# A change to a kernel

A Trainium2 kernel in Tile. Each change is traced through the code before it is run; then its result is given, and at the end why.

## The inputs

From the reference program:

~~~python
D_MODEL = 1024
BATCH = 1
SEQ = 4096
DEPTH = 1
CHUNK = 64
D_MIX = D_MODEL
D_POOL = D_MIX // 2
D_RWKV = D_MIX - D_POOL
POOL_WINDOWS = (2, 4, 8, 16)
N_POOL_GROUPS = len(POOL_WINDOWS)
POOL_GROUP = D_POOL // N_POOL_GROUPS
HEAD_SIZE = 64
N_RWKV_HEADS = D_RWKV // HEAD_SIZE
DECAY_LORA = 64
ICLR_LORA = 64
RWKV_SPLITS = (D_RWKV, DECAY_LORA, D_RWKV, D_RWKV, ICLR_LORA, D_RWKV)
D_RWKV_SEG = sum(RWKV_SPLITS)
N_IN = 2 * D_POOL + D_RWKV_SEG
NORM_EPS = 1e-6
GN_EPS = 64e-5
L2_EPS = 1e-12
kernel_name = "hybrid_pool_rwkv7_adaln_block"
_first_inputs = setup_inputs
_narrow_inputs = setup_inputs
~~~

The reference program's inputs, by name, type and shape:

~~~text
x: float32 [1, 4096, 1024]
c: float32 [1, 1024]
w_ada: float32 [1, 1024, 3072]
b_ada: float32 [1, 3072]
norm_g: float32 [1, 1024]
w_in: float32 [1, 1024, 3200]
pool_w: float32 [1, 4, 128, 128]
pool_scale: float32 [1, 512]
mu_shift: float32 [1, 2176]
w0: float32 [1, 512]
w_up: float32 [1, 64, 512]
a0: float32 [1, 512]
a_up: float32 [1, 64, 512]
k_k: float32 [1, 512]
k_a: float32 [1, 512]
r_k: float32 [1, 512]
ln_w: float32 [1, 512]
ln_b: float32 [1, 512]
w_out: float32 [1, 1024, 1024]
final_g: float32 [1024]
~~~

## The kernel

This version passes the check below. Parts that the changes do not touch are left out, as marked.

~~~python
import itertools
import math
from contextlib import ExitStack
import concourse.bass as bass
import concourse.tile as tile
from concourse import mybir
from concourse.masks import make_identity
from concourse._compat import with_exitstack
F32 = mybir.dt.float32
F32R = mybir.dt.float32r
F16 = mybir.dt.float16
I32 = mybir.dt.int32
AF = mybir.ActivationFunctionType
ALU = mybir.AluOpType
AX = mybir.AxisListType
PSUM = bass.MemoryType.PSUM
DRAM = bass.MemoryType.DRAM
P = 128
D = 1024
KT = D // P
NPAIR = 4
NH = 8
HS = 64
C = 64
NM_POOL = 8
NM_RWKV = 17
HALO = 32
NORM_EPS = 1e-6
GN_EPS = 64e-5
L2_EPS = 1e-12
EXP_HALF = math.exp(-0.5)
WINDOWS = (2, 4, 8, 16)
V_BADA = 0
V_NG = 24
V_PS = 32
V_MU = 36
V_W0 = 53
V_A0 = 57
V_KK = 61
V_KA = 65
V_RK = 69
V_LNW = 73
V_LNB = 77
NV = 81
# ... lines 45 to 60 left out
):
    nc = tc.nc
    T = x.shape[0]
# ... lines 64 to 67 left out
    NCH = TB2 // C
    NI = NCH * NH
    FS, FT, FA, FM, FB, FY, FC = 2, 5, 2, 1, 0, 1, 0
    FI = [5 + ((i + 1) * 0 // 10 - i * 0 // 10) for i in range(17)]
    PF = 0.6
    V, A, G, PE, SP = nc.vector, nc.scalar, nc.gpsimd, nc.tensor, nc.sync
    cpool = ctx.enter_context(tc.tile_pool(name="cpool", bufs=1))
    dram = ctx.enter_context(tc.tile_pool(name="dram", bufs=1, space=DRAM))
    hT_hi = dram.tile([KT, P, HALO + T], F16, tag="hhi", name="hT_hi")
    hT_lo = dram.tile([KT, P, HALO + T], F16, tag="hlo", name="hT_lo")
    wo_d = [dram.tile([KT, P, D], F32, tag=f"wo{i}", name=f"wo_d{i}") for i in range(2)]
    mixp_d = [dram.tile([P, NPAIR, TB1], F32, tag=f"mp{i}", name=f"mixp{i}") for i in range(NB1)]
    mixr_d = [dram.tile([P, NPAIR, TB1], F32, tag=f"mr{i}", name=f"mixr{i}") for i in range(NB1)]
    ident = cpool.tile([P, P], F32, name="ident")
    make_identity(nc, ident)
    nhalf = cpool.tile([P, 16], F32, name="nhalf")
    G.memset(nhalf, -0.5)
    vec = cpool.tile([P, NV], F32, name="vec")
    SP.dma_start(vec, vecs)
    up_w, up_a, up_l = (cpool.tile([P, 512], F32R, name=n) for n in ("up_w", "up_a", "up_l"))
    def pow2_scale(pool, psp, am, n, name):
        mx = pool.tile([P, 8], F32, tag="p2_mx", name=f"{name}_mx")
        for j0 in range(0, n, 4):
            m = min(4, n - j0)
            pt = psp.tile([P, 512], F32, tag="misc", name=f"{name}_t{j0}")
# ... lines 93 to 96 left out
        eb = pool.tile([P, 8], I32, tag="p2_eb", name=f"{name}_eb")
        V.tensor_scalar(eb[:, :n], mx[:, :n].bitcast(I32), 0x7F800000, None, op0=ALU.bitwise_and)
        si = cpool.tile([P, 2 * n], I32, tag=f"{name}_si", name=f"{name}_si")
# ... lines 100 to 102 left out
    def split_w(hi, lo, raw, s):
        A.activation(hi, raw, AF.Identity, bias=0.0, scale=s)
        V.scalar_tensor_tensor(lo, raw, s, hi, op0=ALU.mult, op1=ALU.subtract)
    w2stack = ExitStack()
    w2pool = w2stack.enter_context(tc.tile_pool(name="w2pool", bufs=1))
    w2_hi, w2_lo = {}, {}
    x0 = [w2pool.tile([P, TB1], F32, tag=f"w2{'hl'[k % 2]}{13 + k // 2}", name=f"x0_{k}") for k in range(KT)]
    c1 = cpool.tile([P, NM_RWKV], F32, name="c1")
    c2 = cpool.tile([P, NM_RWKV], F32, name="c2")
    with ExitStack() as ph:
        st = ph.enter_context(tc.tile_pool(name="st", bufs=8))
        w1pool = ph.enter_context(tc.tile_pool(name="w1pool", bufs=1))
        sm = ph.enter_context(tc.tile_pool(name="sm1", bufs=2))
        wk = ph.enter_context(tc.tile_pool(name="wk1", bufs=2))
        psm = ph.enter_context(tc.tile_pool(name="psm1", bufs=2, space=PSUM))
        psp = ph.enter_context(tc.tile_pool(name="psp1", bufs=5, space=PSUM))
        ones = w1pool.tile([P, P], F32, name="ones")
        G.memset(ones, 1.0)
        cb = w1pool.tile([P, D], F32, name="cb")
        crow = w1pool.tile([P, D], F32, tag="junk", name="crow")
        SP.dma_start(crow[0:1], c)
        for j in range(2):
            pt = psm.tile([P, 512], F32, tag="misc", name=f"cb{j}")
            PE.matmul(pt, ones[0:1, :], crow[0:1, j * 512 : j * 512 + 512], start=True, stop=True)
            A.copy(cb[:, j * 512 : j * 512 + 512], pt)
        mod = w1pool.tile([P, 24], F32, name="mod")
        order = list(range(8, 16)) + list(range(0, 8)) + list(range(16, 24))
        junk = w1pool.tile([P, D], F32, tag="junk", name="junk")
        def ada(j):
            wt = st.tile([P, D], F32, tag="st", name=f"wada{j}")
            SP.dma_start(wt, w_ada[j * P : (j + 1) * P, :])
            V.tensor_tensor_reduce(
                out=junk, in0=wt, in1=cb, scale=1.0, scalar=0.0,
                op0=ALU.mult, op1=ALU.add, accum_out=mod[:, j : j + 1],
            )
        w1_hi = [w1pool.tile([P, KT, P], F16, tag=f"w1h{m}", name=f"w1h{m}") for m in range(NM_POOL)]
        w1_lo = [w1pool.tile([P, KT, P], F16, tag=f"w1l{m}", name=f"w1l{m}") for m in range(NM_POOL)]
        ez = w1pool.tile([P, 4], F32, name="ez")
        eu = w1pool.tile([P, 4], F32, name="eu")
        def prep_group(raws, his, los, name):
            n = len(raws)
            am = sm.tile([P, 8], F32, tag="am", name=f"{name}_am")
            for j, r in enumerate(raws):
                V.tensor_reduce(am[:, j : j + 1], r, axis=AX.XY, op=ALU.max, apply_absolute_value=True)
            sc = pow2_scale(sm, psm, am, n, name)
            for j, r in enumerate(raws):
                split_w(his[j], los[j], r, sc[:, j : j + 1])
            return sc
        def load_x(b, j):
            xt = st.tile([P, D], F32, tag="st", name=f"xt{b}_{j}")
            SP.dma_start(xt, x[b * TB1 + j * P : b * TB1 + (j + 1) * P, :])
            return xt
        def row_scale(b, ss):
            V.tensor_scalar(ss, ss, 1.0 / D, NORM_EPS, op0=ALU.mult, op1=ALU.add)
            rs = sm.tile([P, 4], F32, tag="rs", name=f"rs{b}")
            G.tensor_tensor(rs, ss, nhalf[:, :4], op=ALU.pow)
            pr = psm.tile([P, 512], F32, tag="misc", name=f"pr{b}")
            for j in range(4):
                PE.transpose(pr[:, j * P : (j + 1) * P], rs[:, j : j + 1].to_broadcast([P, P]), ident)
            rb = wk.tile([P, 512], F32, tag="rb", name=f"rb{b}")
            A.copy(rb, pr)
            return rb
        def rms(b, xs):
            ss = sm.tile([P, 4], F32, tag="ss", name=f"ss{b}")
            for j in range(4):
                xt = xs[j]
                A.activation(xt, xt, AF.Square, accum_out=ss[:, j : j + 1])
            return row_scale(b, ss)
        def hidden(b, rb, k):
            t0 = b * TB1
            hi = wk.tile([P, 512], F16, tag="hi", name=f"hi{b}_{k}", bufs=11)
            lo = wk.tile([P, 512], F16, tag="lo", name=f"lo{b}_{k}", bufs=11)
# ... lines 175 to 180 left out
            else:
                xk = wk.tile([P, 512], F32, tag="xk", name=f"xk{b}_{k}", bufs=5)
# ... lines 183 to 190 left out
        def load_z(q):
            zr[q] = []
            for g in (2 * q, 2 * q + 1):
                raw = st.tile([P, KT, P], F32, tag="st", name=f"wz{g}")
                SP.dma_start(raw, w_in[4 + g])
                zr[q].append(raw)
        def prep_z(q):
            a = 4 + 2 * q
            sc = prep_group(zr[q], w1_hi[a : a + 2], w1_lo[a : a + 2], f"scz{q}")
            V.tensor_scalar_mul(ez[:, 2 * q : 2 * q + 2], sc[:, 2:4], 0.5)
        def scale_z(q):
            V.tensor_scalar_mul(ez[:, 2 * q : 2 * q + 2], ez[:, 2 * q : 2 * q + 2], i_h)
        def load_u(q):
            ur[q] = []
            for g in (2 * q, 2 * q + 1):
                wu = st.tile([P, D], F32, tag="st", name=f"wuT{g}")
                SP.dma_start(wu, w_uT[g])
                ur[q].append(wu)
        def prep_u(q):
            raws = []
            for g in (2 * q, 2 * q + 1):
                wu = ur[q][g - 2 * q]
                raw = st.tile([P, KT, P], F32, tag="st", name=f"wu{g}")
                for k2 in range(2):
                    pt = psm.tile([P, 512], F32, tag="misc", name=f"wup{g}_{k2}")
# ... lines 216 to 223 left out
        def scale_u(q):
            e = eu[:, 2 * q : 2 * q + 2]
            V.tensor_scalar_mul(e, e, i_h)
            V.tensor_mul(e, e, ez[:, 2 * q : 2 * q + 2])
        def load_x0(k):
            SP.dma_start(x0[k], xT[k * P : (k + 1) * P, 0:TB1])
            sq = wk.tile([P, TB1], F32, tag="tz", name=f"sq{k}", bufs=4)
            A.activation(sq, x0[k], AF.Square)
            if k == 0:
                pm.append(psm.tile([P, TB1], F32, tag="misc", name="pm"))
            PE.matmul(pm[0], ones, sq, start=(k == 0), stop=(k == KT - 1))
        def rms0():
            sb = wk.tile([P, TB1], F32, tag="tz", name="sb", bufs=4)
            A.copy(sb, pm[0])
            pt = psm.tile([P, 512], F32, tag="misc", name="sbt")
            for j in range(4):
                PE.transpose(pt[:, j * P : (j + 1) * P], sb[:, j * P : (j + 1) * P], ident)
            ss = sm.tile([P, 4], F32, tag="ss", name="ss0")
            V.tensor_copy(ss, pt.rearrange("p (j m) -> p j m", j=4)[:, :, 0])
            rb = row_scale(0, ss)
            pm.append(rb)
        pw = w1pool.tile([P, 4, P], F32, name="pw")
        def load_pw():
            SP.dma_start(pw, pool_w)
        shift_s = w1pool.tile([P, KT], F32, name="shift_s")
        gs_s = w1pool.tile([P, KT], F32, name="gs_s")
        hb = w1pool.tile([P, 2], F32, name="hb")
        def gain():
            V.tensor_add(mod[:, 8:16], mod[:, 8:16], vec[:, V_BADA + 8 : V_BADA + 16])
            V.scalar_tensor_tensor(gs_s, mod[:, 8:16], 1.0, vec[:, V_NG : V_NG + 8], op0=ALU.add, op1=ALU.mult)
            V.tensor_reduce(hb[:, 0:1], gs_s, axis=AX.X, op=ALU.max, apply_absolute_value=True)
# ... lines 255 to 290 left out
        def prep_w2(g):
            ms = [0, 1, 2, 3, 4] if g == 0 else list(range(4 * g + 1, 4 * g + 5))
            rs = []
            for m in ms:
                raw = st.tile([P, KT, P], F32, tag="st", name=f"w2raw{m}")
                SP.dma_start(raw, w_in[NM_POOL + m])
                rs.append(raw)
                w2_hi[m] = w2pool.tile([P, KT, P], F16, tag=f"w2h{m}", name=f"w2h{m}")
                w2_lo[m] = w2pool.tile([P, KT, P], F16, tag=f"w2l{m}", name=f"w2l{m}")
# ... lines 300 to 302 left out
            iw = sm.tile([P, 5], F32, tag="iw", name=f"iw{g}")
# ... lines 304 to 307 left out
        def prep_gate():
            for j in order[16:]:
                ada(j)
            V.tensor_add(mod[:, 16:24], mod[:, 16:24], vec[:, V_BADA + 16 : V_BADA + 24])
            grow = gate["row"] = w1pool.tile([P, D], F32, tag="junk", name="grow")
            for k2 in range(2):
                pt = psm.tile([P, 512], F32, tag="misc", name=f"gr{k2}")
                for j in range(4):
                    col = 16 + 4 * k2 + j
                    PE.transpose(pt[:, j * P : (j + 1) * P], mod[:, col : col + 1].to_broadcast([P, P]), ident)
                A.copy(grow[:, 512 * k2 : 512 * k2 + 512], pt)
        def prep_wo(k):
            wt = st.tile([P, D], F32, tag="st", name=f"wo{k}")
            SP.dma_start(wt, w_out[k])
            V.tensor_mul(wt, wt, gate["row"])
            hi = st.tile([P, D], F32R, tag="st", name=f"woh{k}")
            A.copy(hi, wt)
            SP.dma_start(wo_d[0][k], hi.bitcast(F32))
            lo = st.tile([P, D], F32R, tag="st", name=f"wol{k}")
            V.tensor_sub(lo, wt, hi.bitcast(F32))
            SP.dma_start(wo_d[1][k], lo.bitcast(F32))
        zh = w1pool.tile([P, KT, HALO], F16, name="zh")
# ... lines 330 to 332 left out
        rc = w1pool.tile([P, 16], F32, name="rc")
        for t in range(16):
            G.memset(rc[:, t : t + 1], 1.0 / (t + 1))
        rcg = w1pool.tile([P, 4, 16], F32, name="rcg")
        for g, win in enumerate(WINDOWS):
            V.tensor_scalar_max(rcg[:, g, :], rc, 1.0 / win)
        halo = w1pool.tile([P, 4, 16], F32, name="halo")
        G.memset(halo, 0.0)
        def proj(b, hs, ms):
            pps = [psp.tile([P, 512], F32, tag="pp", name=f"pp{b}_{m}") for m in ms]
            for k, (hi, lo) in enumerate(hs):
                for m, pp in zip(ms, pps):
                    PE.matmul(pp, w1_hi[m][:, k, :], hi, start=(k == 0), stop=False)
                    PE.matmul(pp, w1_hi[m][:, k, :], lo, start=False, stop=False)
                    PE.matmul(pp, w1_lo[m][:, k, :], hi, start=False, stop=(k == KT - 1))
            return pps
        def gated(b, g, pz):
            tz = wk.tile([P, 512], F32, tag="tz", name=f"tz{b}_{g}", bufs=4)
            A.activation(tz, pz, AF.Tanh, bias=0.0, scale=ez[:, g : g + 1])
            V.scalar_tensor_tensor(tz, tz, 1.0, pz, op0=ALU.add, op1=ALU.mult)
            return tz
        def pooled(b, g, pu, tz):
            win = WINDOWS[g]
            up = wk.tile([P, 528], F32, tag="up", name=f"up{b}_{g}")
# ... lines 357 to 360 left out
            while sh < win:
                nlo = 16 - (win - 2 * sh) if 2 * sh < win else 16
                nx = wk.tile([P, 528], F32, tag=f"sum{sh % 3}", name=f"sum{b}_{g}_{sh}", bufs=1)
                V.tensor_add(nx[:, nlo:528], cur[:, nlo:528], cur[:, nlo - sh : 528 - sh])
                cur, sh = nx, 2 * sh
            df = wk.tile([P, 512], F32, tag="df", name=f"df{b}_{g}")
# ... lines 367 to 372 left out
        def side(b):
            todo = [(lambda q=q: prep_w2(q)) for q in range(4)] + [prep_gate]
            todo += [(lambda k=k: (prep_wo(k), prep_wo(k + 1), prep_wo(k + 2), prep_wo(k + 3))) for k in (0, 4)]
            for f in todo[max(b - 1, 0) : b] if b < NB1 - 1 else todo[max(b - 1, 0) :]:
                f()
        def prep_lora():
            lora = st.tile([P, 512], F32, tag="st", name="lora")
            SP.dma_start(lora, lora_up)
            for o in (0, 64):
                A.copy(up_w[o : o + 64], lora[0:64])
                A.copy(up_a[o : o + 64], lora[64:128])
            V.tensor_sub(up_l[0:64], lora[0:64], up_w[0:64].bitcast(F32))
            V.tensor_sub(up_l[64:128], lora[64:128], up_a[64:128].bitcast(F32))
        NA = 3
        for b in range(NB1):
            if b == 0:
# ... lines 389 to 393 left out
                pooled(b, 0, pu, tzs[0])
            else:
                pz, pu = proj(b, hs, (4, 0))
                pooled(b, 0, pu, gated(b, 0, pz))
# ... lines 398 to 400 left out
            for g in range(1, 4):
                if b == 0:
                    tz = tzs[g]
                else:
                    (pz,) = proj(b, hs, (4 + g,))
                    tz = gated(b, g, pz)
                if g == 2 and b + 1 < NB1:
                    rb = rms(b + 1, [load_x(b + 1, j) for j in range(4)])
                if g == 3 and b + 1 < NB1:
                    nh = [hidden(b + 1, rb, k) for k in range(NA)]
                (pu,) = proj(b, hs, (g,))
# ... lines 412 to 414 left out
    with ExitStack() as ph:
        k2c = ph.enter_context(tc.tile_pool(name="k2c", bufs=1))
        hp = ph.enter_context(tc.tile_pool(name="hp", bufs=3))
        wk = ph.enter_context(tc.tile_pool(name="wk2", bufs=1))
        sm = ph.enter_context(tc.tile_pool(name="sm2", bufs=2))
        blk = ph.enter_context(tc.tile_pool(name="blk", bufs=1))
        ps_pj = ph.enter_context(tc.tile_pool(name="ps_pj", bufs=3, space=PSUM))
        ps_sc = ph.enter_context(tc.tile_pool(name="ps_sc", bufs=2, space=PSUM))
        ps_x = ph.enter_context(tc.tile_pool(name="ps_x", bufs=2, space=PSUM))
        ps_s = ph.enter_context(tc.tile_pool(name="ps_s", bufs=1, space=PSUM))
        bones = k2c.tile([P, P], F32R, name="bones")
        cmat = k2c.tile([P, P], F32, name="cmat")
        G.memset(cmat, 0.0)
        G.memset(cmat[0:64, 0:64], 1.0)
        G.memset(cmat[64:128, 64:128], 1.0)
        A.copy(bones, cmat)
        V.scalar_tensor_tensor(cmat, cmat, -1.0 / HS, ident, op0=ALU.mult, op1=ALU.add)
        hsel = k2c.tile([P, 32], F32, name="hsel")
        G.memset(hsel, 0.0)
        G.memset(hsel[0:64, 0:1], 1.0)
        G.memset(hsel[64:128, 1:2], 1.0)
        ssb = k2c.tile([P, TB2], F32, name="ssb")
        mask = k2c.tile([P, P], F32, name="mask")
        G.memset(mask, 1.0)
        for pb in range(2):
            for fb in range(2):
                mv = mask[64 * pb : 64 * pb + 64, 64 * fb : 64 * fb + 64]
                G.affine_select(
                    out=mv, in_=mv, pattern=[[1, 64]],
                    compare_op=ALU.is_gt if fb == 0 else ALU.is_ge,
                    fill=0.0, base=0, channel_multiplier=-1,
                )
        rst = k2c.tile([P, TB2], F32, name="rst")
        G.memset(rst, 1.0)
        for j in range(NCH):
            G.memset(rst[:, j * C : j * C + 1], 0.0)
        pv = k2c.tile([P, 9, 4], F32, name="pv")
# ... lines 452 to 458 left out
        NPT = 2
        Ppad = [k2c.tile([P, NCH, C + 1], F32, name=f"Ppad{j}") for j in range(NPT)]
        for t_ in Ppad:
            G.memset(t_[:, :, 0:1], 1.0)
        zw = k2c.tile([P, 64], F32, name="zw")
        G.memset(zw, 0.0)
        one = k2c.tile([P, 1], F32, name="one")
        G.memset(one, 1.0)
        S = k2c.tile([P, NPAIR, P], F32, name="S")
        G.memset(S, 0.0)
        cexp = -EXP_HALF * 0.5
        def front(b, f):
# ... lines 471 to 473 left out
            for q in range(2):
                for hx, tag, src in ((hh, "hh", hT_hi), (hl, "hl", hT_lo)):
                    ht = hp.tile([P, 4, TB2 + 1], F16, tag=tag, name=f"{tag}{b}_{q}")
                    SP.dma_start(ht, src[4 * q : 4 * q + 4, :, a0_:a1_].rearrange("k p t -> p k t"))
                    hx += [ht[:, k, :] for k in range(4)]
            def seg(m, name, bufs=1):
                pp = ps_pj.tile([P, TB2 + 1], F32, tag="pj", name=f"pj{b}_{m}")
                for k in range(KT):
                    if k:
                        yield
                    PE.matmul(pp, w2_hi[m][:, k, :], hh[k], start=(k == 0), stop=False)
                    PE.matmul(pp, w2_hi[m][:, k, :], hl[k], start=False, stop=False)
                    PE.matmul(pp, w2_lo[m][:, k, :], hh[k], start=False, stop=(k == KT - 1))
                sg = wk.tile([P, TB2], F32, tag=name, name=f"{name}{b}_{m}", bufs=bufs)
                A.activation(sg, pp[:, 1:], AF.Identity, bias=0.0, scale=c1[:, m : m + 1])
                V.scalar_tensor_tensor(sg, pp[:, :TB2], c2[:, m : m + 1], sg, op0=ALU.mult, op1=ALU.add)
                return sg
            AR = blk.tile([P, NPAIR, NCH, 2, C], F32, tag="AR", name=f"AR{b}", bufs=2)
            bon = blk.tile([P, NPAIR, TB2], F32, tag="bon", name=f"bon{b}", bufs=2)
            szt = blk.tile([P, NPAIR, TB2], F32, tag="szt", name=f"szt{b}", bufs=2)
            pc = blk.tile([P, NPAIR, NCH], F32, tag="pc", name=f"pc{b}", bufs=2)
            UV = blk.tile([P, NCH, 512], F32, tag="UV", name=f"UV{b}", bufs=2)
            f.update(AR=AR, bon=bon, szt=szt, pc=pc, UV=UV)
            lo = yield from seg(0, "ta")
            A.activation(lo[0:64], lo[0:64], AF.Tanh)
            xw = wk.tile([P, TB2], F32R, tag="xw", name=f"xw{b}")
            xi = wk.tile([P, TB2], F32R, tag="xi", name=f"xi{b}")
            A.copy(xw[0:64], lo[0:64])
            V.tensor_sub(xw[64:128], lo[0:64], xw[0:64].bitcast(F32))
            A.copy(xi[64:128], lo[64:128])
            V.tensor_sub(xi[0:64], lo[64:128], xi[64:128].bitcast(F32))
            yield
            c3 = lambda t_: t_.rearrange("q (c t) -> q c t", c=NCH)
            late = None
            sqs = []
            for p in range(NPAIR):
                kS = yield from seg(1 + 4 * p, "kS")
                sq = wk.tile([P, TB2], F32, tag=f"sq{p}", name=f"sq{b}_{p}")
                sqs.append(sq)
                A.activation(sq, kS, AF.Square, scale=vec[:, V_KK + p : V_KK + p + 1])
                if late is not None:
                    late()
                yield
                rS = yield from seg(2 + 4 * p, "rS")
                pl = ps_pj.tile([P, TB2], F32, tag="pj", name=f"pl{b}_{p}")
                ps_ = slice(p * P, (p + 1) * P)
                PE.matmul(pl, up_w[:, ps_], xw, start=True, stop=False)
                PE.matmul(pl, up_l[0:64, ps_], xw[0:64], start=False, stop=True)
                tw = wk.tile([P, TB2], F32, tag="tw", name=f"tw{b}_{p}")
                A.activation(tw, pl, AF.Tanh, bias=pv[:, HW0, p : p + 1], scale=0.5)
                A.activation(tw, tw, AF.Identity, bias=one, scale=1.0)
                L = wk.tile([P, TB2], F32, tag="L", name=f"L{b}_{p}")
# ... lines 526 to 528 left out
                Pi = wk.tile([P, TB2], F32, tag="Pi", name=f"Pi{b}_{p}")
                A.activation(Pi, L, AF.Exp, bias=0.0, scale=-cexp)
                yield
                vS = yield from seg(3 + 4 * p, "vS", bufs=2)
                if p == 0:
                    BK = f["BK"] = blk.tile([P, NPAIR, NCH, 2, C], F32, tag="BK", name=f"BK{b}")
                pa = ps_pj.tile([P, TB2], F32, tag="pj", name=f"pa{b}_{p}")
                PE.matmul(pa, up_a[:, ps_], xi, start=True, stop=False)
                PE.matmul(pa, up_l[64:128, ps_], xi[64:128], start=False, stop=True)
                ta = wk.tile([P, TB2], F32, tag="ta", name=f"ta{b}_{p}")
                A.activation(ta, pa, AF.Tanh, bias=pv[:, HA0, p : p + 1], scale=0.5)
                tb = wk.tile([P, TB2], F32, tag="L", name=f"tb{b}_{p}")
                V.scalar_tensor_tensor(tb, ta, 1.0, kS, op0=ALU.add, op1=ALU.mult)
                A.activation(ta, ta, AF.Identity, bias=pv[:, OKA, p : p + 1], scale=pv[:, HKA, p : p + 1])
                V.scalar_tensor_tensor(AR[:, p, :, 0, :], c3(kS), vec[:, V_KK + p : V_KK + p + 1], Pp[:, :, 0:C], op0=ALU.mult, op1=ALU.mult)
                V.scalar_tensor_tensor(BK[:, p, :, 0, :], c3(tb), pv[:, NKK, p : p + 1], c3(Pi), op0=ALU.mult, op1=ALU.mult)
                V.tensor_mul(ta, ta, kS)
                V.tensor_mul(BK[:, p, :, 1, :], c3(ta), c3(Pi))
                V.tensor_mul(AR[:, p, :, 1, :], c3(rS), Pp[:, :, 1:])
                G.tensor_copy(pc[:, p, :], Pp[:, :, C])
                V.scalar_tensor_tensor(rS, rS, pv[:, HRK, p : p + 1], ta, op0=ALU.mult, op1=ALU.mult)
                rh = wk.tile([P, TB2], F32R, tag="tw", name=f"rh{b}_{p}")
                A.copy(rh, rS)
                rl = wk.tile([P, TB2], F32R, tag="ta", name=f"rl{b}_{p}")
                V.tensor_sub(rl, rS, rh.bitcast(F32))
                yield
                zS = yield from seg(4 + 4 * p, "zS")
                tz = wk.tile([P, TB2], F32, tag="L", name=f"tz{b}_{p}")
                A.activation(tz, zS, AF.Tanh, bias=0.0, scale=0.5)
                V.scalar_tensor_tensor(szt[:, p, :], tz, 1.0, zS, op0=ALU.add, op1=ALU.mult)
                vps = ps_pj.tile([P, 4, P], F32, tag="pj", name=f"vps{b}_{p}")
                for j in range(2):
                    PE.matmul(vps[:, j, :], vS[:, j * P : (j + 1) * P], cmat, start=True, stop=True)
                if p == NPAIR - 1:
                    for q in range(NPAIR):
                        PE.matmul(vps[32 * q : 32 * q + 32, 2:4, :], hsel, sqs[q].rearrange("q (j t) -> q j t", j=2), start=True, stop=True)
                    A.copy(ssb.rearrange("q (j t) -> q j t", j=2), vps[:, 2:4, :])
                for j in range(2):
                    A.copy(
                        UV[64:128].rearrange("q (c j) e -> q c j e", j=2)[:, :, j, p * P : (p + 1) * P],
                        vps[64 * j : 64 * j + 64, 0:2],
                    )
                def late(p=p, rh=rh, rl=rl, vS=vS):
                    pb = ps_pj.tile([P, TB2], F32, tag="pj", name=f"pb{b}_{p}")
                    PE.matmul(pb, bones, rh, start=True, stop=False)
                    PE.matmul(pb, bones, rl, start=False, stop=True)
                    V.tensor_mul(bon[:, p, :], pb, vS)
                if p < NPAIR - 1:
                    yield
            f["late"] = late
            yield
        def scores(b, f, fill):
            AR, BK = f["AR"], f["BK"]
            d2 = sm.tile([64, NI], F32, tag="d2", name=f"d2_{b}")
            d2T = sm.tile([P, 32], F32, tag="d2T", name=f"d2T{b}")
            sc = blk.tile([P, NI, P], F32, tag="sc", name=f"sc{b}")
            BT = blk.tile([P, NCH, 512], F32, tag="BT", name=f"BT{b}")
            for ch in range(NCH):
                pts = [pool.tile([P, 512], F32, tag=tg, name=f"scp{b}_{ch}_{tg}") for pool, tg in ((ps_sc, "sc"), (ps_x, "px"))]
                for j in range(4):
                    for hq in range(2):
                        o = 64 * hq
                        PE.matmul(
                            pts[hq][:, j * P : (j + 1) * P],
                            BK[o : o + 64, j, ch].rearrange("q a t -> q (a t)"),
                            AR[o : o + 64, j, ch].rearrange("q a t -> q (a t)"),
                            start=True, stop=True,
                        )
                for hq in range(2):
                    V.tensor_mul(
                        sc[:, ch * NH : (ch + 1) * NH, :].rearrange("q (j h) t -> q j h t", h=2)[:, :, hq],
                        pts[hq].rearrange("q (j t) -> q j t", j=4),
                        mask.unsqueeze(1).to_broadcast([P, 4, P]),
                    )
                fill(2 * FS)
                if ch == 1:
                    pt = ps_sc.tile([P, 512], F32, tag="sc", name=f"d2p{b}")
                    for c_ in range(NCH):
                        PE.transpose(pt[:64, c_ * P : (c_ + 1) * P], ssb[:, c_ * C : (c_ + 1) * C], ident)
                    V.tensor_scalar_max(
                        d2.rearrange("q (c p h) -> q c p h", c=NCH, h=2),
                        pt[:64].rearrange("q (c p e) -> q c p e", c=NCH, e=32)[:, :, :, 0:2], L2_EPS * L2_EPS,
                    )
                    V.reciprocal(d2, d2)
                    for g in range(2):
                        V.transpose(d2T[64 * g : 64 * g + 64], d2)
                if ch == 0:
                    f["late"]()
                pt = ps_sc.tile([P, 512], F32, tag="sc", name=f"btp{b}_{ch}")
                for p in range(NPAIR):
                    bc = sm.tile([P, P], F32, tag="bc", name=f"bc{b}_{ch}_{p}", bufs=4)
                    A.activation(bc, BK[:, p, ch].rearrange("q a t -> q (a t)"), AF.Identity, bias=0.0, scale=f["pc"][:, p, ch : ch + 1])
                    PE.transpose(pt[:, p * P : (p + 1) * P], bc, ident)
                A.copy(BT[:, ch, :], pt)
                fill(FS)
                if ch % 2 == 0:
                    run(gns[0], 1)
            f["sc"], f["BT"], f["d2T"] = sc, BT, d2T
        def inverse(b, f, fill):
            fi = iter(FI)
            sc, d2T = f["sc"], f["d2T"]
            MT = f["UV"][0:64].rearrange("q c (h t) -> q (c h) t", h=NH)
            for kb in range(2):
                o = 32 * kb
                A.copy(MT[o : o + 32, :, 0:32], sc[o : o + 32, :, o : o + 32])
            fill(next(fi))
            Ab = blk.tile([P, 32, 32], F32, tag="Ab", name=f"Ab{b}")
            W = blk.tile([P, 16, 32], F32, tag="W", name=f"W{b}")
            V.transpose(Ab[0:64], MT[:, :, 0:32].rearrange("s i t -> s t i"))
            V.tensor_mul(Ab[0:64], Ab[0:64], d2T[0:64].unsqueeze(2).to_broadcast([64, 32, 32]))
            A.copy(Ab[64:128], Ab[0:64])
            for g in range(2):
                A.copy(W[64 * g : 64 * g + 64], Ab[64 * g : 64 * g + 64].rearrange("q (t g) s -> q t g s", g=2)[:, :, g, :])
            for k in range(30, 0, -1):
                r0 = (k + 1) // 2
                n = 16 - r0
                tmp = blk.tile([P, 16, 32], F32, tag="Wt", name=f"Wt{b}_{k}")
# ... lines 646 to 651 left out
                if k % 2 == 0:
                    fill(next(fi))
            Wf = W.rearrange("q t c -> q (t c)")
            for kb in range(2):
# ... lines 656 to 659 left out
            V.tensor_mul(W, W, d2T.unsqueeze(1).to_broadcast([P, 16, 32]))
            fill(next(fi))
            for g in range(2):
                V.transpose(MT[:, :, 0:32].rearrange("c i (t g) -> c g t i", g=2)[:, g], W[64 * g : 64 * g + 64])
            A.copy(MT[32:64, :, 32:64], MT[32:64, :, 0:32])
            G.memset(MT[32:64, :, 0:32], 0.0)
            fill(FT)
            MQ = blk.tile([P, NI, 32], F32, tag="Ab", name=f"MQ{b}")
            V.transpose(MQ[0:32], MT[0:32, :, 0:32])
            fill(FT)
            pt = ps_sc.tile([P, 512], F32, tag="sc", name=f"qp{b}")
            for j in range(8):
                for q in range(4):
                    i = 8 * q + j
                    PE.matmul(pt[32 * q : 32 * q + 32, j * 32 : (j + 1) * 32], sc[0:32, i, 32:64], MQ[0:32, i, :], start=True, stop=True)
            for q in range(4):
                A.copy(MQ[32:64, 8 * q : 8 * q + 8, :], pt[32 * q : 32 * q + 32, 0:256].rearrange("t (i c) -> t i c", c=32))
            fill(FT)
            pt = ps_sc.tile([P, 512], F32, tag="sc", name=f"m21p{b}")
            for j in range(8):
                for q in range(4):
                    i = 8 * q + j
                    PE.matmul(pt[32 * q : 32 * q + 32, j * 32 : (j + 1) * 32], MQ[32:64, i, :], MT[32:64, i, 32:64], start=True, stop=True)
            for q in range(4):
                A.copy(MT[0:32, 8 * q : 8 * q + 8, 32:64], pt[32 * q : 32 * q + 32, 0:256].rearrange("c (i t) -> c i t", t=32))
        def chain(b, f, fill):
            AR, UV, sc, BT, pc = f["AR"], f["UV"], f["sc"], f["BT"], f["pc"]
            MT = UV[0:64].rearrange("q c (h t) -> q (c h) t", h=NH)
            for ch in range(NCH):
                pxs, xas = [], []
                psn = ps_s.tile([P, NPAIR, HS], F32, tag="psn", name=f"psn{b}_{ch}")
                if ch % 2 == 0:
                    y = blk.tile([P, 512], F32, tag="y", name=f"y{b}_{ch}", bufs=3)
                for g in range(2):
                    px = ps_x.tile([P, 512], F32, tag="px", name=f"px{b}_{ch}_{g}")
                    pxs.append(px)
                    PE.matmul(px[64:128, 511:512], zw, zw[:, 0:1], start=True, stop=True, skip_group_check=True)
                    for j in range(4):
                        h = 4 * g + j
                        PE.matmul(
                            px[0:64, j * HS : (j + 1) * HS], sc[64:128, ch * NH + h, 0:64],
                            UV[64:128, ch, h * HS : (h + 1) * HS], start=(j == 0), stop=False, skip_group_check=True,
                        )
                    for q in range(2):
                        PE.matmul(
                            px[:, q * P : (q + 1) * P], AR[:, 2 * g + q, ch].rearrange("q a t -> q (a t)"),
                            S[:, 2 * g + q, :], start=False, stop=(q == 1), skip_group_check=True,
                        )
                    xa = blk.tile([64, 256], F32, tag=("W", "Wt")[g], name=f"xa{b}_{ch}_{g}")
                    A.copy(xa, px[0:64, 0:256])
                    xas.append(xa)
                fill(FA)
                for g in range(2):
                    px, xa = pxs[g], xas[g]
                    if g:
                        fill(FM)
                    for j in range(4):
                        o, c = 64 * (j % 2), 256 + HS * (j // 2)
                        PE.matmul(
                            px[o : o + 64, c : c + HS], MT[:, ch * NH + 4 * g + j, :],
                            xa[:, j * HS : (j + 1) * HS], start=(j % 2 == 0), stop=True, skip_group_check=True,
                        )
                    for hf in range(2):
                        A.copy(
                            UV[0:64, ch, 256 * g : 256 * g + 256].rearrange("q (j f e) -> q j f e", f=2, e=HS)[:, :, hf],
                            px[64 * hf : 64 * hf + 64, 256:384].rearrange("q (j e) -> q j e", e=HS),
                        )
                run(gns[0], 1)
                for p in range(NPAIR):
                    A.activation(S[:, p, :], S[:, p, :], AF.Identity, bias=0.0, scale=pc[:, p, ch : ch + 1])
                fill(FB)
                for h in range(NH):
                    o, e = 64 * (h % 2), slice(h * HS, (h + 1) * HS)
                    PE.matmul(psn[o : o + 64, h // 2, :], BT[:, ch, e], UV[:, ch, e], start=True, stop=True)
                for hf in range(2):
                    o = 64 * hf
                    sv = S[o : o + 64, :, o : o + 64]
                    V.tensor_add(sv, psn[o : o + 64], sv)
                for g in range(2):
                    px = pxs[g]
                    if g:
                        fill(FY)
                    for j in range(4):
                        h = 4 * g + j
                        PE.matmul(
                            px[64:128, j * HS : (j + 1) * HS], sc[:, ch * NH + h, 64:128],
                            UV[:, ch, h * HS : (h + 1) * HS], start=False, stop=True, skip_group_check=True,
                        )
                    A.copy(y[64 * (ch % 2) : 64 * (ch % 2) + 64, 256 * g : 256 * g + 256], px[64:128, 0:256])
                run(gns[0])
                if ch % 2 == 1:
                    gns[0] = gn(b, f, ch // 2, y)
                    run(gns[0], 1)
                fill(FC)
        def gn(b, f, j, y):
            bon, szt = f["bon"], f["szt"]
            ysq = blk.tile([P, 512], F32, tag="y", name=f"ysq{b}_{j}", bufs=3)
            A.activation(ysq, y, AF.Square)
            var = sm.tile([P, NH], F32, tag="var", name=f"var{b}_{j}")
            V.tensor_reduce(var, ysq.rearrange("q (h j) -> q h j", h=NH), axis=AX.X, op=ALU.add)
            V.tensor_scalar(var, var, 1.0 / HS, GN_EPS, op0=ALU.mult, op1=ALU.add)
            rstd = sm.tile([P, NH], F32, tag="rstd", name=f"rstd{b}_{j}")
            G.tensor_tensor(rstd, var, nhalf[:, :NH], op=ALU.pow)
            yield
            V.tensor_mul(
                y.rearrange("q (h j) -> q h j", h=NH), y.rearrange("q (h j) -> q h j", h=NH),
                rstd.unsqueeze(2).to_broadcast([P, NH, HS]),
            )
            yield
            gn_out(b, f, j, y)
        def gn_out(b, f, j, y):
            bon, szt = f["bon"], f["szt"]
            pt = ps_sc.tile([P, 512], F32, tag="sc", name=f"ytp{b}_{j}")
            mx = blk.tile([P, NPAIR, P], F32, tag="y", name=f"mx{b}_{j}", bufs=3)
            for p in range(NPAIR):
                PE.transpose(pt[:, p * P : (p + 1) * P], y[:, p * P : (p + 1) * P], ident)
            for p in range(NPAIR):
                A.activation(mx[:, p, :], pt[:, p * P : (p + 1) * P], AF.Identity, bias=pv[:, HLB, p : p + 1], scale=pv[:, HLW, p : p + 1])
            V.tensor_add(mx, mx, bon[:, :, j * P : (j + 1) * P])
            V.tensor_mul(mx, mx, szt[:, :, j * P : (j + 1) * P])
            t0 = b * TB2 + j * P
            SP.dma_start(mixr_d[t0 // TB1][:, :, t0 % TB1 : t0 % TB1 + P], mx)
        wo = [[[None, None] for _ in range(KT)] for _ in range(2)] + [[]]
        def load_wo():
            i = 0
            for k in range(KT):
                for part in range(2):
                    for n in range(2):
                        tg = f"w2{'hl'[i % 2]}{i // 2}"
                        wt = w2pool.tile([P, 512], F32R, tag=tg, name=f"wo{part}_{k}_{n}")
# ... lines 790 to 792 left out
            for n in range(2):
                fg = w2pool.tile([P, 512], F32, tag=f"w2{'hl'[n]}{NM_RWKV - 1}", name=f"fg{n}")
                SP.dma_start(fg, final_g[:, 512 * n : 512 * n + 512].to_broadcast([P, 512]))
                wo[2].append(fg)
        def run(g, n=100000):
            for _ in range(n):
                if next(g, run) is run:
                    return
        def project(b):
            bd, o = b * TB2 // TB1, b * TB2 % TB1
            if b % 2 == 0:
                mh = blk.tile([P, KT, TB2], F32R, tag="AR", name=f"mh{b}", bufs=2)
                ml = blk.tile([P, KT, TB2], F32R, tag="UV", name=f"ml{b}", bufs=2)
            else:
                mh = blk.tile([P, KT, TB2], F32R, tag="BK", name=f"mh{b}")
                ml = [wk.tile([P, TB2], F32R, tag=n, name=f"ml{b}_{n}") for n in ("kS", "rS", "zS", "sq0", "tw", "ta", "L", "Pi")]
            for q, src in enumerate((mixp_d, mixr_d)):
                ks = slice(4 * q, 4 * q + 4)
                mk = blk.tile([P, 4, TB2], F32, tag=("bon", "szt")[q], name=f"mk{b}_{q}", bufs=2)
                SP.dma_start(mk, src[bd][:, :, o : o + TB2])
                A.copy(mh[:, ks, :], mk)
                if b % 2 == 0:
                    V.tensor_sub(ml[:, ks, :], mk, mh[:, ks, :].bitcast(F32))
                else:
                    for k in range(4 * q, 4 * q + 4):
                        V.tensor_sub(ml[k], mk[:, k - 4 * q], mh[:, k, :].bitcast(F32))
            for j in range(TB2 // P):
                t0 = b * TB2 + j * P
                xt = [hp.tile([P, 512], F32, tag=("hh", "hl")[n], name=f"x3_{b}_{j}_{n}") for n in range(2)]
                ss = sm.tile([P, 2], F32, tag="ss3", name=f"ss3_{b}_{j}")
                ts_ = slice(j * P, (j + 1) * P)
                for n in range(2):
                    ns = slice(512 * n, 512 * n + 512)
                    SP.dma_start(xt[n], x[t0 : t0 + P, ns])
                    po = ps_pj.tile([P, 512], F32, tag="pj", name=f"po{b}_{j}_{n}")
                    for k in range(KT):
                        PE.matmul(po, mh[:, k, ts_], wo[0][k][n], start=(k == 0), stop=False)
                        PE.matmul(po, mh[:, k, ts_], wo[1][k][n], start=False, stop=False)
                        PE.matmul(po, (ml[:, k] if b % 2 == 0 else ml[k])[:, ts_], wo[0][k][n], start=False, stop=(k == KT - 1))
                        yield
                    V.tensor_add(xt[n], po, xt[n])
                    sq = blk.tile([P, 512], F32, tag="Ab", name=f"sq3_{b}_{j}_{n}")
                    A.activation(sq, xt[n], AF.Square, accum_out=ss[:, n : n + 1])
                rs = sm.tile([P, 1], F32, tag="rs3", name=f"rs3_{b}_{j}")
# ... lines 837 to 862 left out
_INS = ["x", "xT", "c", "w_ada", "vecs", "w_in", "w_uT", "pool_w", "lora_up", "w_out", "final_g"]
# ... lines 864 to 878 left out
    tiles = [np.arange(m * P, (m + 1) * P) for m in range(NM_POOL)] + [base + o for o in order]
# ... lines 880 to 899 left out
def kernel(**inputs):
# ... lines 901 to 906 left out
    T = laid["x"].shape[0]
    nc = _bacc.Bacc("TRN2", target_bir_lowering=False, num_devices=1)
    arrays, args = {}, []
    for name in _INS:
        a = _np.ascontiguousarray(laid[name])
        arrays[f"in_{name}_dram"] = a
        args.append(nc.dram_tensor(f"in_{name}_dram", a.shape, _mybir.dt.from_np(a.dtype), kind="ExternalInput").ap())
    args.append(nc.dram_tensor("out_0_dram", (T, D), F32, kind="ExternalOutput").ap())
# ... lines 915 to 919 left out
~~~

## The check

Each version is built for the chip and then run in the instruction-level simulator with its race detector on. The run must end, and the outputs must be finite and agree with the reference within bounds. A version can fail by a data race, a semaphore race, a deadlock, NaN or inf, wrong values, a read of memory that it has not written, or a refusal by the build. The simulator fills memory that was never written with NaN and refuses most reads of bytes that still belong to an earlier tile. Tile gives a tile its slot at its first write; tiles of one tag take their slots in the order in which the code first writes them, while other ready work may be reordered; a deadlock over slots is found when the kernel is built.

## Change 1, to the kernel above

~~~diff
--- before.py
+++ after.py
@@ -67,8 +67,8 @@
     NB2 = T // TB2
     NCH = TB2 // C
     NI = NCH * NH
-    FS, FT, FA, FM, FB, FY, FC = 2, 5, 2, 1, 0, 1, 0
-    FI = [5 + ((i + 1) * 0 // 10 - i * 0 // 10) for i in range(17)]
+    FS, FT, FA, FB, FY = 2, 5, 2, 2, 2
+    FI = [5 - i % 2 for i in range(17)]
     PF = 0.6
     V, A, G, PE, SP = nc.vector, nc.scalar, nc.gpsimd, nc.tensor, nc.sync
     cpool = ctx.enter_context(tc.tile_pool(name="cpool", bufs=1))
@@ -460,11 +460,9 @@
         Ppad = [k2c.tile([P, NCH, C + 1], F32, name=f"Ppad{j}") for j in range(NPT)]
         for t_ in Ppad:
             G.memset(t_[:, :, 0:1], 1.0)
-        zw = k2c.tile([P, 64], F32, name="zw")
-        G.memset(zw, 0.0)
         one = k2c.tile([P, 1], F32, name="one")
         G.memset(one, 1.0)
-        S = k2c.tile([P, NPAIR, P], F32, name="S")
+        S = k2c.tile([P, NPAIR, HS], F32, name="S")
         G.memset(S, 0.0)
         cexp = -EXP_HALF * 0.5
         def front(b, f):
@@ -600,7 +598,7 @@
                         pts[hq].rearrange("q (j t) -> q j t", j=4),
                         mask.unsqueeze(1).to_broadcast([P, 4, P]),
                     )
-                fill(2 * FS)
+                fill(FS + 1)
                 if ch == 1:
                     pt = ps_sc.tile([P, 512], F32, tag="sc", name=f"d2p{b}")
                     for c_ in range(NCH):
@@ -667,6 +665,8 @@
             MQ = blk.tile([P, NI, 32], F32, tag="Ab", name=f"MQ{b}")
             V.transpose(MQ[0:32], MT[0:32, :, 0:32])
             fill(FT)
+            f["px"] = [ps_x.tile([P, 512], F32, tag="px", name=f"px{b}_{hf}") for hf in range(2)]
+            run(lead(b, f, 0))
             pt = ps_sc.tile([P, 512], F32, tag="sc", name=f"qp{b}")
             for j in range(8):
                 for q in range(4):
@@ -682,75 +682,81 @@
                     PE.matmul(pt[32 * q : 32 * q + 32, j * 32 : (j + 1) * 32], MQ[32:64, i, :], MT[32:64, i, 32:64], start=True, stop=True)
             for q in range(4):
                 A.copy(MT[0:32, 8 * q : 8 * q + 8, 32:64], pt[32 * q : 32 * q + 32, 0:256].rearrange("c (i t) -> c i t", t=32))
+        def lead(b, f, ch):
+            UV, sc, (pe, po) = f["UV"], f["sc"], f["px"]
+            par = 256 * (ch % 2)
+            for p in range(NPAIR):
+                for hf, px in ((0, pe), (1, po)):
+                    h, o = 2 * p + hf, 64 * hf
+                    PE.matmul(
+                        px[o : o + 64, par + p * HS : par + (p + 1) * HS], sc[64:128, ch * NH + h, 0:64],
+                        UV[64:128, ch, h * HS : (h + 1) * HS], start=(p == 0), stop=False, skip_group_check=True,
+                    )
+                yield
         def chain(b, f, fill):
             AR, UV, sc, BT, pc = f["AR"], f["UV"], f["sc"], f["BT"], f["pc"]
             MT = UV[0:64].rearrange("q c (h t) -> q (c h) t", h=NH)
+            pe, po = f["px"]
+            uo = 4 * HS
             for ch in range(NCH):
-                pxs, xas = [], []
-                psn = ps_s.tile([P, NPAIR, HS], F32, tag="psn", name=f"psn{b}_{ch}")
+                par = 256 * (ch % 2)
+                psn = ps_s.tile([P, 512], F32, tag="psn", name=f"psn{b}_{ch}")
                 if ch % 2 == 0:
                     y = blk.tile([P, 512], F32, tag="y", name=f"y{b}_{ch}", bufs=3)
-                for g in range(2):
-                    px = ps_x.tile([P, 512], F32, tag="px", name=f"px{b}_{ch}_{g}")
-                    pxs.append(px)
-                    PE.matmul(px[64:128, 511:512], zw, zw[:, 0:1], start=True, stop=True, skip_group_check=True)
-                    for j in range(4):
-                        h = 4 * g + j
-                        PE.matmul(
-                            px[0:64, j * HS : (j + 1) * HS], sc[64:128, ch * NH + h, 0:64],
-                            UV[64:128, ch, h * HS : (h + 1) * HS], start=(j == 0), stop=False, skip_group_check=True,
-                        )
-                    for q in range(2):
-                        PE.matmul(
-                            px[:, q * P : (q + 1) * P], AR[:, 2 * g + q, ch].rearrange("q a t -> q (a t)"),
-                            S[:, 2 * g + q, :], start=False, stop=(q == 1), skip_group_check=True,
-                        )
-                    xa = blk.tile([64, 256], F32, tag=("W", "Wt")[g], name=f"xa{b}_{ch}_{g}")
-                    A.copy(xa, px[0:64, 0:256])
+                yv = y[64 * (ch % 2) : 64 * (ch % 2) + 64].rearrange("q (j f e) -> q j f e", f=2, e=HS)
+                uv = UV[0:64, ch, :].rearrange("q (j f e) -> q j f e", f=2, e=HS)
+                for p in range(NPAIR):
+                    cs = slice(par + p * HS, par + (p + 1) * HS)
+                    for ar in range(2):
+                        for hf, px in ((0, pe), (1, po)):
+                            o, ro = 64 * hf, 64 * (hf ^ ar)
+                            PE.matmul(
+                                px[ro : ro + 64, cs], AR[o : o + 64, p, ch, ar, :], S[o : o + 64, p, :],
+                                start=(p == 0 and ar == 1), stop=(ar == 0), skip_group_check=True,
+                            )
+                xas = []
+                for hf, px in ((0, pe), (1, po)):
+                    xa = blk.tile([64, 256], F32, tag=("W", "Wt")[hf], name=f"xa{b}_{ch}_{hf}")
+                    A.copy(xa, px[64 * hf : 64 * hf + 64, par : par + 256])
                     xas.append(xa)
                 fill(FA)
-                for g in range(2):
-                    px, xa = pxs[g], xas[g]
-                    if g:
-                        fill(FM)
-                    for j in range(4):
-                        o, c = 64 * (j % 2), 256 + HS * (j // 2)
+                nl = lead(b, f, ch + 1) if ch + 1 < NCH else iter(())
+                for p in range(NPAIR):
+                    for hf in range(2):
                         PE.matmul(
-                            px[o : o + 64, c : c + HS], MT[:, ch * NH + 4 * g + j, :],
-                            xa[:, j * HS : (j + 1) * HS], start=(j % 2 == 0), stop=True, skip_group_check=True,
+                            psn[64 * hf : 64 * hf + 64, uo + p * HS : uo + (p + 1) * HS],
+                            MT[:, ch * NH + 2 * p + hf, :], xas[hf][:, p * HS : (p + 1) * HS],
+                            start=True, stop=True, skip_group_check=True,
                         )
-                    for hf in range(2):
-                        A.copy(
-                            UV[0:64, ch, 256 * g : 256 * g + 256].rearrange("q (j f e) -> q j f e", f=2, e=HS)[:, :, hf],
-                            px[64 * hf : 64 * hf + 64, 256:384].rearrange("q (j e) -> q j e", e=HS),
-                        )
+                    run(nl, 1)
+                for hf in range(2):
+                    A.copy(uv[:, :, hf], psn[64 * hf : 64 * hf + 64, uo:].rearrange("q (j e) -> q j e", e=HS))
                 run(gns[0], 1)
                 for p in range(NPAIR):
                     A.activation(S[:, p, :], S[:, p, :], AF.Identity, bias=0.0, scale=pc[:, p, ch : ch + 1])
                 fill(FB)
                 for h in range(NH):
                     o, e = 64 * (h % 2), slice(h * HS, (h + 1) * HS)
-                    PE.matmul(psn[o : o + 64, h // 2, :], BT[:, ch, e], UV[:, ch, e], start=True, stop=True)
-                for hf in range(2):
-                    o = 64 * hf
-                    sv = S[o : o + 64, :, o : o + 64]
-                    V.tensor_add(sv, psn[o : o + 64], sv)
-                for g in range(2):
-                    px = pxs[g]
-                    if g:
-                        fill(FY)
-                    for j in range(4):
-                        h = 4 * g + j
-                        PE.matmul(
-                            px[64:128, j * HS : (j + 1) * HS], sc[:, ch * NH + h, 64:128],
-                            UV[:, ch, h * HS : (h + 1) * HS], start=False, stop=True, skip_group_check=True,
-                        )
-                    A.copy(y[64 * (ch % 2) : 64 * (ch % 2) + 64, 256 * g : 256 * g + 256], px[64:128, 0:256])
+                    PE.matmul(
+                        psn[o : o + 64, (h // 2) * HS : (h // 2 + 1) * HS], BT[:, ch, e], UV[:, ch, e],
+                        start=True, stop=True, skip_group_check=True,
+                    )
+                V.tensor_add(S, psn[:, 0:uo].rearrange("q (j e) -> q j e", e=HS), S)
+                for h in range(NH):
+                    hf, o = h % 2, 64 * (1 - h % 2)
+                    PE.matmul(
+                        (pe, po)[hf][o : o + 64, par + (h // 2) * HS : par + (h // 2 + 1) * HS],
+                        sc[:, ch * NH + h, 64:128], UV[:, ch, h * HS : (h + 1) * HS],
+                        start=False, stop=True, skip_group_check=True,
+                    )
+                for hf, px in ((0, pe), (1, po)):
+                    o = 64 * (1 - hf)
+                    A.copy(yv[:, :, hf], px[o : o + 64, par : par + 256].rearrange("q (j e) -> q j e", e=HS))
                 run(gns[0])
                 if ch % 2 == 1:
                     gns[0] = gn(b, f, ch // 2, y)
                     run(gns[0], 1)
-                fill(FC)
+                fill(FY)
         def gn(b, f, j, y):
             bon, szt = f["bon"], f["szt"]
             ysq = blk.tile([P, 512], F32, tag="y", name=f"ysq{b}_{j}", bufs=3)
~~~

### Trace

1. The diff, hunk by hunk.
- Hunk 1: fill constants; `FM` and `FC` go, `FB` and `FY` become 2, `FI` alternates 5, 4 over 17 entries.
- Hunk 2: `zw` removed; `S` shrinks from `[P, 4, 128]` (block-diagonal) to `[P, 4, 64]`.
- Hunk 3: `fill(2 * FS)` becomes `fill(FS + 1)` in `scores`.
- Hunk 4: `inverse` allocates two `px` tiles (pool `ps_x`, tag "px", bufs=2) and runs `lead(b, f, 0)`.
- Hunk 5: new `lead`; `chain` rewritten. `pe` and `po` live for the whole block, columns `par` = 0 or 256. `psn` grows to a full bank (`ps_s`, bufs=1). `xa` keeps tags W and Wt.

2. Removed names. `FM`, `FC` and `zw` appear in printed code only inside the replaced `chain`. Parts of `front`, `inverse` and `project` and the driver are left out. `inverse` prints two `next(fi)` calls plus 15 for even k from 30 to 2, total 17, equal to the length of `FI`.

3. Slots of tag "px". Can the two slots deadlock? `scores(b)` uses `pts[1]` on this tag, and its last reader is the mask `V.tensor_mul`. `pe` and `po` are first written in `lead(b, f, 0)`, after those reads. They are released after the last `yv` copy of `chain(b)`. `fill` appears to drive `front`, which uses `ps_pj`; `gn_out` uses `ps_sc`. The next `scores` needs a "px" slot only after `chain(b)`, as it did before when `chain` held both slots per chunk. PSUM stays 3+2+2+1 = 8 banks, since `psn` was already padded to a bank. No cycle shows.

4. What `lead` reads. `sc[64:128, ..., 0:64]` is written by the mask multiply in `scores`. `UV[64:128]` is written by the `A.copy` from `vps` in `front`. `inverse` writes only `UV[0:64]` as `MT`. Both inputs exist before `lead(b, f, 0)`. Head h = 2p+hf goes to `pe[0:64]` (even) or `po[64:128]` (odd), columns par+64p.

5. Layout of `S`. Old: head 2p at rows 0:64, columns 0:64; head 2p+1 at rows 64:128, columns 64:128. New: `S[o:o+64, p, :]` holds head 2p+hf. The update writes `psn[o:o+64, (h//2)*64...]` with o = 64*(h%2), and `V.tensor_add(S, psn[:, 0:uo]..., S)` matches [128, 4, 64] with one PSUM input. All 256 columns are written on both halves. The decay `pc[:, p, ch]` is per partition and scales the same rows as before. The mapping holds.

6. Written-bits in `pe`, chunk 0. The Trainium skill, "PSUM — Partial Sum Buffer", states that a start matmul clears the bits over the whole bank on the quadrants it writes only, and that a non-start matmul overwrites where the bit is clear.
- `lead` p=0, start: clears `pe` quadrants 0-1, writes columns 0:64. p=1..3 overwrite 64:256 and set bits.
- `chain` ar=0, hf=0: ro = 0, `start=(p == 0 and ar == 1)` is False, adds A·S onto the lead value.
- p=0, ar=1, hf=0: ro = 64, start: clears `pe` quadrants 2-3 only. p=1..3 overwrite there.
- `po` is the mirror: lead and ar=0 on 64:128, ar=1 on 0:64.
The start of the R part leaves the X bits alone.

7. Does `lead(ch+1)` break an open group? Its start at p=0 clears `pe[0:64]` and `po[64:128]` bits across the bank. The X group of chunk ch ended before the `xa` copies, and only bits are cleared. The open Y group sits on `pe[64:128]` and `po[0:64]`. The final matmuls use hf = h%2, o = 64*(1-h%2): even heads add to `pe[64:128]`, odd to `po[0:64]`, where ar=1 set the bits. ch=1: par = 256, lead wrote 256:512, ar=1 start clears the Y quadrants after chunk 0's adds were issued; the matmuls complete in program order by the same page. ch=2 reuses columns 0:256, in the X halves last read by the `xa` copies and in the Y halves by the `yv` copies of ch=0. ch=3: `nl` is empty. `run(nl, 1)` four times executes all four p bodies, each ending in `yield`. The accumulation is intact on every trip.

8. Row tiles in one bank. The same page warns that TensorE writes from different row tiles of one tiling mode collide in one bank × quadrant.
- `pe[0:64]`: lead uses rows 64:128, ar=0 uses rows 0:64, both K=64, M=64. This is the suspicion.
- For ch≥1 the order on TensorE is lead p=3, then eight `BT` matmuls, eight Y matmuls, then ar=0. The `BT` matmuls read `UV[:, ch, e]`, written by the `uv` copies, which wait on the `psn` matmuls. They use all 128 rows, and so do the Y matmuls, which write `pe` and `po` themselves. The ar=0 matmul also waits on `V.tensor_add(S, ...)`, which waits on the `BT` matmuls, issued after the lead.
- For ch=0 the `qp` and `m21p` matmuls, with ScalarE copies between them, stand after the lead in code order.
- The reverse pair: ar=0 into `pe[0:64]`, then lead(ch+1) into `pe`. The `xa` copy on ScalarE reads that bank after the ar matmuls, and Tile orders the later TensorE write of the bank behind it.
- `po`: lead, ar=0 and ar=1 all use rows 64:128. `pe` ar=0 and ar=1 both use rows 0:64. Neighbouring hf=0 and hf=1 matmuls from different rows go to different banks.
- `MT` matmuls (rows 0:64) into `psn` interleave with lead (rows 64:128) into `pe` and `po`: different banks.
The pair is separated by engine-crossing waits for ch≥1, and less tightly for ch=0, where `S` of a block may be ready late or early.

9. `psn`. `MT` results go to columns 256:512, each start and stop, both halves, fully written before the `uv` copies read `psn[.., uo:]`. `xa` is at partitions 0:64, as is `MT`. The `uv` copies overwrite `UV[0:64, ch]`, which is `MT` of this chunk. All eight `MT` matmuls come first in code, and Tile tracks that write after read. `uv[:, :, hf]` puts head 2j+hf at columns (2j+hf)*64. The `BT` matmuls write columns 0:256 after those copies through `UV`.

10. Order of `S` and output. The ar matmuls read `S` before the decay activation, as in the old code. `yv[:, :, hf]` takes `px[64*(1-hf):...]`, the Y rows of step 7, and fills all 512 columns of its half of `y`. The next chunk's ar matmuls into the same banks are serialized behind these ScalarE reads by Tile. Operands: `AR[o:o+64, p, ch, ar, :]` and `S[o:o+64]` start at the same partition, all fp32, outputs start at 0 or 64.

11. Weighing. No fault is certain. The values trace through, bits are right, slots and banks do not grow. The riskiest new access is the ar=0 matmul into `pe[0:64]` from rows 0:64 after lead from rows 64:128; `V.tensor_add(S, psn[:, 0:uo]..., S)` closes it for later chunks, and the dependent matmuls of `inverse` stand between for chunk 0. Shifted fill counts only move `front` and `project` work. The forecast is a pass, with a bank conflict at chunk 0 the residual risk.

Verdict before the run: it passes the check (chance of passing: 72 in 100).

### Result

The version failed with a data race.

~~~text
PsumBankConflict: PSUM bank conflict (core 0): PE WRITE(px15_0_24035) and the earlier PE WRITE(px15_0_24035) both use PSUM bank 5, partitions 0-31, and nothing orders them: the earlier instruction is PE instruction #21612 and engine PE is only synchronized with PE instructions through #21597. PSUM collision: two Tensor Engine matmuls from different row tiles (stationary operands at SBUF partitions 64 and 0, tiling mode 64x64) write the same PSUM bank quadrant (partitions 0-63 and 0-63) without ordering. The PE array runs different row tiles of one tiling mode concurrently; on trn2 this is NRT error 1004 (PSUM_COLLISION) at 4 or more fp32 columns per matmul and silently wrong sums at 1-2 columns.
Prior Instruction I-24043 :  PE Matmult out=[dt.float32@px15_0_24035_set+192:[[512, 64], [1, 64]]] in=[dt.float32@UV15_22200_set+131456:[[2048, 64], [1, 64]], dt.float32@sc15_23515_set+262912:[[4096, 64], [1, 64]]] start_tensor_calc=False stop_tensor_calc=False tile_size=(64, 64) tile_position=(64, 0) 
Current Instruction I-24130 :  PE Matmult out=[dt.float32@px15_0_24035_set:[[512, 64], [1, 64]]] in=[dt.float32@S_3688_set:[[256, 64], [1, 64]], dt.float32@AR15_22196_set:[[2048, 64], [1, 64]]] start_tensor_calc=False stop_tensor_calc=True tile_size=(64, 64) tile_position=(0, 0) 
~~~

## Trying a fix

Step 8's chunk-0 suspicion: I-24043 (#21612) is the lead write at `px15_0_24035_set+192`, rows 64; I-24130 is the ar=0 write, rows 0. PE is synchronized only through #21597, and ar=0 needs no `inverse` result. A ScalarE read must separate them.

~~~diff
--- before.py
+++ after.py
@@ -668,4 +668,6 @@
             f["px"] = [ps_x.tile([P, 512], F32, tag="px", name=f"px{b}_{hf}") for hf in range(2)]
             run(lead(b, f, 0))
+            xl = blk.tile([64, 256], F32, tag="Wt", name=f"xl{b}")
+            A.copy(xl, f["px"][0][0:64, 0:256])
             pt = ps_sc.tile([P, 512], F32, tag="sc", name=f"qp{b}")
             for j in range(8):
@@ -691,5 +693,5 @@
                     PE.matmul(
                         px[o : o + 64, par + p * HS : par + (p + 1) * HS], sc[64:128, ch * NH + h, 0:64],
-                        UV[64:128, ch, h * HS : (h + 1) * HS], start=(p == 0), stop=False, skip_group_check=True,
+                        UV[64:128, ch, h * HS : (h + 1) * HS], start=(p == 0), stop=True, skip_group_check=True,
                     )
                 yield
~~~

The copy waits for all four lead writes to `pe`, and every ar=0 write overlaps the range it reads, so each must wait for it. Later chunks keep the chain through `V.tensor_add`. Tag Wt gains no space: `xl` falls between the last `tmp` and `xa`. `stop=True` changes no accumulation. The remaining risk is that the simulator objects to this partial-sum read, or a later-chunk conflict that this one hid; a pass is likely. Chance of passing: 83 in 100.

The patched version passed the check.

The run confirms that a ScalarE read of `pe[0:64, 0:256]` after the lead removes the reported conflict; the patched version was not run on a chip. The patch cures the fault by a real wait. It gives up chunk 0's freedom to start the ar=0 matmuls straight after the lead and adds a copy nobody reads. The try said that every ar=0 write overlaps the range the copy reads. That holds only for the four into `pe[0:64]`; the four into `po[64:128]` do not, and they need no such wait, because they use rows 64:128 as the lead does. Nor must the separation be a ScalarE read: any wait that follows the lead's completion would do. `stop=True` was not tested alone. For later chunks the lead's place ahead of the `BT` matmuls remains issue order.

## Why change 1 failed

The rule that decides the case stands in the message and in the Trainium skill, "PSUM — Partial Sum Buffer": different row tiles of one tiling mode may not write one bank quadrant unordered.

In the kernel before the change the `AR` matmul that followed used all 128 rows, another tiling mode, and the `MT` matmuls into that bank waited on the `xa` copy.

On a chip (not run), overlapping 64-column writes raise error 1004.

The trace in hindsight. Step 8 found the exact pair and then closed it on code order: "For ch=0 the `qp` and `m21p` matmuls, with ScalarE copies between them, stand after the lead in code order." Step 11 repeated it as "the dependent matmuls of `inverse` stand between for chunk 0", which the message contradicts.

The step assumed that TensorE's queue follows the source, although the check states that other ready work may be reordered. At ch=0 nothing ties the operands `AR[o : o + 64, p, ch, ar, :]` and `S[o : o + 64, p, :]` to `MQ` or `MT`. Step 8 noted that `S` "may be ready late or early" and did not follow the early case.

The ch≥1 argument also leans on "issued after the lead", which is again code order. The patched version adds no wait there and passed, so the check met no conflict in the order that was built. Step 10 holds the firmer argument: the `yv` copy on ScalarE reads the bank of `pe` after lead(ch+1) in the code, and Tile serializes accesses of two engines to one bank of a tile, so the copy waits for that lead and the next chunk's ar=0 writes wait for the copy. Chunk 0 had no such access between its lead and its ar=0 writes. The counts in steps 2 and 3 (17 fills, 8 banks) hold.

To carry over. When work is hoisted so that two matmuls from different row tiles of one tiling mode write one PSUM bank quadrant, look for a chain of waits from the completion of the first to the start of the second, such as a copy on another engine that reads what the first wrote and that the second must wait for. Instructions that merely stand between them in the source do not order them, and the first trip of the loop needs its own check.
